# A change to a kernel

A Trainium2 kernel in raw Bass. Each change is traced through the code before it is run; then its result is given, and at the end why.

## The inputs

From the reference program:

~~~python
D_MODEL = 1024
BATCH = 1
SEQ = 256
DEPTH = 2
HEAD_DIM = 64
N_HEADS = D_MODEL // HEAD_DIM
MIX_WIDTH = N_HEADS * HEAD_DIM
N_MIXERS = 3
Q_BLOCK = 128
ROPE_THETA = 10000.0
EPS = 1e-6
NEG_INF = -1e30
BIG = 1e30
SCALE = HEAD_DIM ** -0.5
NSA_KV_HEADS = 4
NSA_CMP_LEN = 32
NSA_CMP_STRIDE = 16
NSA_SLC_LEN = 64
NSA_TOPK = 16
NSA_WINDOW = 512
NSA_Q_BLOCK = 64
A_IN = MIX_WIDTH + 6 * NSA_KV_HEADS * HEAD_DIM + 3 * N_HEADS + MIX_WIDTH
SWA_KV_HEADS = 2
SWA_WINDOW = 128
B_IN = MIX_WIDTH + 2 * SWA_KV_HEADS * HEAD_DIM + MIX_WIDTH
C_IN = 3 * MIX_WIDTH + N_HEADS + MIX_WIDTH
DEPTH_2 = 1
CHUNK = 64
N_META = 16
QBLK = 128
SB_HEADS = 8
SB_HEAD_DIM = D_MODEL // SB_HEADS
DF_HEADS = 8
DF_HEAD_DIM = D_MODEL // (2 * DF_HEADS)
SB_W = SB_HEADS * SB_HEAD_DIM
DF_QK_W = DF_HEADS * 2 * DF_HEAD_DIM
DF_V_W = DF_HEADS * 2 * DF_HEAD_DIM
IN_W = 3 * SB_W + 2 * DF_QK_W + DF_V_W
D_FF = -(-(8 * D_MODEL) // (3 * 256)) * 256
_drawn_inputs = setup_inputs
def setup_inputs(seed=0):
    out = dict(first_inputs(seed))
    for name, value in second_inputs(seed + 1).items():
        if name != "x":
            out[name + "_2"] = value
    return out
def setup_inputs(seed=0):
    import zlib
    import numpy as np
    out = dict(_drawn_inputs(seed))
    spreads = {}
    factors = {'norm_gains': 6.056,
     'a_q_gain': 8.0,
     'a_k_gain': 8.0,
     'a_cmp_pos': 3.177,
     'b_q_gain': 8.0,
     'b_k_gain': 8.0,
     'b_sinks': 64.0,
     'b_gate_2': 22.488,
     'lam_q1_2': 24.248,
     'subln_g_2': 71.064,
     'meta_2': 8.0,
     'norm_mix_g_2': 8.0,
     'w_gate_2': 4.451,
     'lam_k1_2': 7.657,
     'lam_q2_2': 8.0,
     'lam_k2_2': 8.0,
     'w_br_sb_2': 5.866,
     'norm_ffn_g_2': 8.0,
     'w_ffn_gate_2': 3.647,
     'w_ffn_up_2': 3.422,
     'w_ffn_down_2': 3.42}
    for name, (base, spread) in spreads.items():
        noise = np.random.default_rng([zlib.crc32(name.encode()), seed]).standard_normal(out[name].shape)
        drawn = base * np.exp(spread * noise) if base else spread * noise
        out[name] = jnp.asarray(drawn.astype(out[name].dtype))
    for name, factor in factors.items():
        out[name] = (out[name] * factor).astype(out[name].dtype)
    return out
~~~

## The kernel

This version passes the check below. Parts that the changes do not touch are left out, as marked.

~~~python
from contextlib import ExitStack
import numpy as np
import concourse.bass as bass
from concourse import mybir
F = mybir.dt.float32
R = mybir.dt.float32r
B16 = mybir.dt.bfloat16
I32 = mybir.dt.int32
ACT = mybir.ActivationFunctionType
ALU = mybir.AluOpType
X = mybir.AxisListType.X
P = 128
D = 1024
# ... lines 14 to 16 left out
NH = 16
# ... lines 18 to 55 left out
def weight_plan(w):
    chunks = []
    first = {}
    count = [0]
    def add(name, view, a, b, subs, how):
        if name not in first:
            first[name] = count[0]
        chunks.append((view, a, b, subs, how, count[0]))
        count[0] += subs
# ... lines 65 to 117 left out
    return chunks, first, count[0]
def program(nc, io, out):
# ... lines 120 to 124 left out
    with ExitStack() as ctx:
# ... lines 126 to 138 left out
        xn = sb("xn", [P, 2 * D])
# ... lines 140 to 149 left out
        ps = [pairs[i // 2][:, i % 2, :] for i in range(8)]
        S = {}
        for name in (
# ... lines 153 to 159 left out
            "s_ready s_max p_exp p_fac p_ready pt_ps pt_sb pt_dve pv z_t z_free og_ready ot_ps ot_hi ot_lo x_new "
# ... lines 161 to 190 left out
        w1 = xn[:, :].rearrange("p (k l n) -> p k l n", k=2, l=16)
# ... lines 192 to 257 left out
            return ringed[ring_at[s] - RING] + 1 if ring_at[s] >= RING else 0
        def split(ring, s):
            _, a, b = rawsub(s)
            if s in AHEAD:
                i = AHEAD.index(s) % 2
                t = (o2_hi if ring is w_hi else o2_lo)[:, 4 * i:4 * i + 4, :].rearrange("p a n -> p (a n)")
                return t[:, 0:a * b].rearrange("p (a b) -> p a b", a=a)
            if s == first["a_gl"]:
                lo = 0 if ring is w_hi else 48
                return w_hi[:, ring_at[s] % RING, 0:2 * a * b].rearrange("p (a b) -> p a b", a=a)[:, :, lo:lo + b]
            return ring[:, ring_at[s] % RING, 0:a * b].rearrange("p (a b) -> p a b", a=a)
        def zb_log(hh):
            return tmp[:, 384 * hh:384 * hh + (384 if hh < 4 else T)]
        ZB = (3, 4, 6, 7, 5)
        SKB = (0, 1, 2, 0, 1, 2, 0, 2)
        def tok(part, kt):
            return (h_hi, h_lo)[part][:, kt, 0:2 * COL[1]].rearrange("p (a b) -> p a b", b=COL[1])[:, :, 0:P]
        def both_parts(kt):
            return h[:, :, kt, 0:2 * COL[1]].rearrange("p i (a b) -> p i a b", b=COL[1])[:, :, :, 0:P]
        def bc(ap, shape, at):
            return ap.unsqueeze(at).broadcast_to(shape)
        ctx.enter_context(nc.allow_low_precision(reason="float32r halves of exact splits"))
        block = ctx.enter_context(nc.Block())
        JOBS = [(qt, (a, a + 1), brs) for a in range(0, NH, 2) for qt, brs in ((1, (0,)), (1, (1,)), (0, (0, 1)))]
        JQ = 6
        LAG = 3
        J4 = 4
        NJ = len(JOBS)
        WIDE = [(qt, tuple(range(b, b + n))) for a in range(0, NH, 8) for qt, b, n in ((1, a, 4), (1, a + 4, 4), (0, a, 8))]
        LAGW = 2
# ... lines 288 to 294 stand in the diff
            return pairs[1 - j % 2]
        def quad_at(j):
            q, r = divmod(j - JQ - LAG - 1, JQ)
            return q if r == 0 and 0 <= q < 4 else None
        def quads_after(j):
            return (2 * (j // 3), 2 * (j // 3) + 1) if 0 <= j < len(WIDE) and j % 3 == 2 else ()
        def pt_done(j):
            return ("pt_dve", j // 3 + 1) if j % 3 == 2 else ("pt_sb", j + 1 - (j + 1) // 3)
        def pt_wide(j, u):
            return NJ - NJ // 3 + 2 * j + u + 1
# ... lines 305 to 310 stand in the diff
            xd = io["x"].rearrange("b (t p) d -> p (b t) d", p=P)
            sp.dma_start(xres[:, 0, :], xd[:, 0, :]).then_inc(S["ld_x0"], 16)
            def rows(dst, src):
                sp.dma_start(dst, src).then_inc(S["ld_rows"], 16)
            def weights(n):
                view, a, b, subs, how, s0 = chunks[n]
                if n >= RAW:
                    sp.wait_ge(S["lo_ready"], chunks[n - RAW][5] + chunks[n - RAW][3])
                sp.dma_start(raw[:, n % RAW, 0:a * b].rearrange("p (a b) -> p a b", a=a), view).then_inc(S[f"raw{n % RAW}"], 16)
            first_view = chunks[0][0]
            sp.dma_start(raw[:, 0, 0:SLOT].rearrange("p (a b) -> p a b", a=2), first_view[:, 0:2]).then_inc(S["raw_first"], 16)
            sp.dma_start(raw[:, 0, SLOT:2 * SLOT].rearrange("p (a b) -> p a b", a=2), first_view[:, 2:4]).then_inc(S["raw0"], 16)
            sp.dma_start(xres[:, 1, :], xd[:, 1, :]).then_inc(S["ld_x1"], 16)
            weights(1)
            for i, v in enumerate((io["a_q_gain"], None, io["b_q_gain"], io["b_k_gain"])):
                if v is None:
                    sp.dma_start(gb[:, 1:4, :], io["a_k_gain"].partition_broadcast(P)[:, 0]).then_inc(S["ld_gb"], 16)
                else:
                    j = (0, 0, 4, 5)[i]
                    sp.dma_start(gb[:, j, :], v.partition_broadcast(P)[:, 0]).then_inc(S["ld_gb"], 16)
            weights(2)
            rows(rows_in[0:8], io["norm_mix_g"].rearrange("l (a p) -> (l a) p", p=P))
            rows(rows_in[8:24], io["b_gate"].rearrange("l (a p) -> (l a) p", p=P))
            rows(rows_in[24:56], io["a_cmp_pos"].rearrange("o k (a b) d -> (o k a) (b d)", b=2))
            sp.dma_start(ar[:, 0:G_END], io["c_stage"]).then_inc(S["ld_stage"], 16)
            sp.dma_start(sink, io["b_sinks"].partition_broadcast(P)[:, 0]).then_inc(S["ld_misc"], 16)
            sp.dma_start(sub_g[:, :], io["subln_g"].partition_broadcast(P)[:, 0]).then_inc(S["ld_misc"], 16)
            sp.dma_start(w2, io["a_cmp_w2"].rearrange("o k a n -> (o k a) n")).then_inc(S["ld_w2"], 16)
            for n in range(3, 5):
                weights(n)
# ... lines 341 to 360 left out
        def _(pe):
# ... lines 362 to 412 left out
            def norm_transposes(n, tt):
                for half in range(2):
                    pe.wait_ge(S["n_xn"], 4 * n + 2 * tt + half + 1)
                    for j in range(4):
                        a = D * tt + P * (4 * half + j)
                        last = nc.tensor.transpose(ps[4 + 2 * tt + half][:, P * j:P * j + P], xn[:, a:a + P], ident)
# ... lines 419 to 447 left out
            def head_transposes(e0, phase, srcs):
                for e, src in enumerate(srcs, e0):
                    if e >= (4 if phase else 8):
                        pe.wait_ge(S["tq_dve"], 12 if phase else e - 7)
                    for j, t in enumerate(src):
                        last = nc.tensor.transpose(tbank(phase, e)[:, P * j:P * j + P], t, ident)
                    last.then_inc(S["tq_ps"], 1)
            def q_tiles(tt):
                return [[qr[:, tt, P * k:P * k + P] for k in range(4 * half, 4 * half + 4)] for half in range(2)]
            def q_half(tt, half):
                return [[qr[:, tt, P * k:P * k + P] for k in range(4 * half, 4 * half + 4)]]
            def k_tiles(i, groups):
                return [[kd[i][:, tt, g].rearrange("p u d -> p (u d)") for g in range(groups)] for tt in range(2)]
            def z_tiles(phase, z0, a, b):
                for f in range(a, b):
                    if f >= 2 and not (phase and 3 <= f < 5):
                        pe.wait_ge(S["z_free"], 8 * phase + f - 1)
                    fm_tile(z0 + f, hq(0), hq(1), z_bank(phase, f)[:, 0:T])
            def attention(z0):
                def scores(j):
                    qt, heads, brs = JOBS[j]
                    w = P * (qt + 1)
                    wide = w * len(brs)
                    r = j - J4
                    if r in (0, 1):
                        pe.wait_ge(S["z_free"], 7 + r)
                    elif j >= 2:
                        pe.wait_ge(S["p_exp"], j - 1 if r < 0 else j - 3)
                    b = score_bank(j)
                    rows = b[:, :].rearrange("p (r n) -> p r n", n=w)
                    nb = 4 // (qt + 1)
                    mm(rows[:, :, w - P:w], tri, bc(far, [P, nb, P], 1), start=True, stop=True)
                    for k in (k_hi, k_lo):
                        for i, h in enumerate(heads):
                            last = mm(b[:, wide * i:wide * i + wide], q_st[:, h // 2, h % 2, P * qt:P * qt + P],
# ... lines 483 to 489 stand in the diff
                        sem, count = pt_done(j - 2)
                        pe.wait_ge(S[sem], count)
                    for i in range(4):
                        last = nc.tensor.transpose(ps[4 + j % 2][:, P * i:P * i + P], tmp[:, 512 * (j % 3) + P * i:512 * (j % 3) + P * i + P], ident)
# ... lines 494 to 500 stand in the diff
                    last.then_inc(S["cm_pt"], 1)
                def compressed_values(quad):
                    pw = pcT.rearrange("p (t h n) -> p t h n", t=2, h=2)
                    for f in (2 * quad, 2 * quad + 1):
                        half = f // 4
                        last = mm(ps[6 + quad % 2][:, T * (f % 2):T * (f % 2) + T], vblk[half][:, P * (f % 4):P * (f % 4) + P], pw[:, :, half, :],
                           start=quad > 0 and f % 2 == 0, stop=True, skip_group_check=quad == 0 or f % 2 == 1)
                    return last
                def pv(j):
                    qt, heads, brs = JOBS[j]
                    quad = j // JQ
                    sem, count = pt_done(j)
                    pe.wait_ge(S[sem], count)
                    if j % JQ == 0 and quad >= 2:
                        pe.wait_ge(S["og_ready"], quad - 1)
                    if quad and j % JQ == 0:
                        compressed_values(quad)
                    for br in brs:
                        for kt in range(qt + 1):
                            for i, h in enumerate(heads):
                                lo, c = 64 * (h % 2), T * (h // 2 % 2) + P * qt
# ... lines 522 to 528 stand in the diff
                        last = compressed_values(0)
                    last.then_inc(S["pv"], 1)
                for j in range(NJ + LAG + 1):
                    if j < NJ:
# ... lines 533 to 543 stand in the diff
                def scores(j):
                    qt, heads = WIDE[j]
                    w = P * (qt + 1)
                    if j == 0:
                        pe.wait_ge(S["rp_free"], 16)
                    elif j == 1:
                        pe.wait_ge(S["z_free"], 11)
                    else:
                        pe.wait_ge(S["p_exp"], NJ + 2 * j - 2)
                    b = score_banks(j)
                    nb = 4 // (qt + 1)
                    for u in range(2):
                        rows = b[:, u, :].rearrange("p (r n) -> p r n", n=w)
                        mm(rows[:, :, w - P:w], tri, bc(far, [P, nb, P], 1), start=True, stop=True)
                        if qt:
                            mm(rows[:, :, 0:P], not_after, bc(far, [P, nb, P], 1), start=False, stop=False, skip_group_check=True)
                    for q, k in ((o2_hi, k_hi), (o2_lo, k_hi), (o2_hi, k_lo)):
                        for i in range(len(heads) // 2):
                            for u in range(2):
                                h, a = heads[2 * i + u], 64 * u
                                last = mm(b[:, u, w * i:w * i + w], q[a:a + 64, h // 2, P * qt:P * qt + P],
                                          k[a:a + 64, h // 8, 0, 0:w], start=False, stop=k is k_lo, skip_group_check=True)
                    last.then_inc(S["s_ready"], 1)
                def transposes(j):
                    if j == 0:
                        pe.wait_ge(S["m_mt"], 1)
                    for u in range(2):
                        pe.wait_ge(S["p_ready"], NJ + 2 * j + u + 1)
                        if j:
                            pe.wait_ge(S["pt_sb"], pt_wide(j - 1, u))
                        for i in range(4):
                            last = nc.tensor.transpose(ps[4 + u][:, P * i:P * i + P], p_buf[j % 3][:, 512 * u + P * i:512 * u + P * i + P], ident)
                        last.then_inc(S["pt_ps"], 1)
                def meta_transposes():
                    pe.wait_ge(S["tq_dve"], 14)
                    pe.wait_ge(S["m_n"], 1)
                    for k in range(KT):
                        last = nc.tensor.transpose(ps[5][:, META * k:META * k + META], meta_in[:, P * k:P * k + P], ident[0:META, 0:META])
                    last.then_inc(S["m_ps"], 1)
                def pv(j):
                    qt, heads = WIDE[j]
# ... lines 585 to 591 stand in the diff
                        for kt in range(qt + 1):
                            for u in range(2):
                                h = heads[2 * i + u]
                                lo, c = 64 * u, T * (h // 2 % 2) + P * qt
                                g = h // 8
                                a = 1024 * (j % 2) + 512 * u + P * (i * (qt + 1) + kt)
                                last = mm(ps[6 + h // 4 % 2][lo:lo + 64, c:c + P], vv[0][:, kt, 64 * g:64 * g + 64], xn[:, a:a + P],
                                          start=kt == 0, stop=kt == qt)
                    last.then_inc(S["pv"], 1)
                for j in range(n + LAGW + 1):
                    if j < n:
                        scores(j)
                    if j == 0:
                        z_tiles(1, z0, 3, 4)
# ... lines 606 to 622 stand in the diff
                    pe.wait_ge(S["ot_lo"], 4 + q + 1)
                weights_ready(s0 + q)
                for j in range(2):
                    last = tm_half(s0 + q, j, 2 * (q % 2) + j, hx(h_hi), hx(h_lo), (2, 3) if q < 2 else (0, 1), k_last=KT)
                last.then_inc(S["sub_used"], 1)
            def out_projection(n, ready, base, step, s0, x, hi_lo):
                th, tl = hi_lo
                for q in range(4):
                    if n == 2:
                        if q:
                            out_first(s0, q)
                        continue
                    if q < 2:
                        pe.wait_ge(S[ready], base + step * (q + 1))
                    elif n == 3:
                        pe.wait_ge(S["y_df"], 8)
                    weights_ready(s0 + q)
                    for j in range(2):
                        last = tm_half(s0 + q, j, 2 * (q % 2) + j, x(th), x(tl), (0, 1) if q < 2 else (2, 3), k_last=KT)
                    last.then_inc(S["sub_used"], 1)
                def rows(q, tt):
                    s = s0 + 4 + q
                    wh, wl = split(w_hi, s), split(w_lo, s)
                    for j in range(2):
                        kt = 4 + 2 * (q % 2) + j
                        last = three(ps[2 * (q // 2) + tt][:, :], x(th)(kt)[tt], x(tl)(kt)[tt], wh[:, j, :], wl[:, j, :], False, kt == KT - 1)
                    return last
                for q in range(4):
                    if q < 2:
# ... lines 652 to 700 left out
            z_tiles(0, za, 0, 1)
# ... lines 702 to 713 left out
            z_tiles(0, za, 1, 2)
            pe.wait_ge(S["rp_out"], 6)
            head_transposes(8, 0, k_tiles(2, 4))
            z_tiles(0, za, 2, 3)
# ... lines 718 to 726 left out
            z_tiles(0, za, 3, 4)
            pe.wait_ge(S["cm_k"], 1)
            nc.tensor.transpose(ps[3][:, 256:320], kcd, ident[0:64, 0:64]).then_inc(S["cm_ps3"], 1)
            z_tiles(0, za, 4, 5)
# ... lines 731 to 737 left out
            pe.wait_ge(S["z_free"], 4)
# ... lines 739 to 755 left out
            z_tiles(1, first["b_z"], 0, 1)
# ... lines 757 to 760 left out
            z_tiles(1, first["b_z"], 1, 3)
# ... lines 762 to 844 left out
            def z_meta_values(quad):
                pe.wait_ge(S["zb_a"], 5 * quad + 5)
                for hh in range(4):
                    a, k = MP * hh, P * (4 * quad + hh)
                    mm(ps[ZB[hh]][:, 0:T], sv[a:a + MP, 2, k:k + P], xn[a:a + MP, 1536:1792], start=True, stop=False)
            def z_values(quad, hh):
# ... lines 851 to 854 left out
                mm(o[:, P:T], vh[:, 1], xn[:, c + T:c + 384], start=False, stop=False, skip_group_check=True)
                mm(o[:, 0:T], vh[:, 0], xn[:, c:c + T], start=False, stop=True).then_inc(S["zb_o"], 1)
# ... lines 857 to 914 left out
            def d_transposes(h):
# ... lines 916 to 919 left out
                wm = xn[:, 1408 + T * (h % 2):1408 + T * (h % 2) + T]
# ... lines 921 to 924 left out
            def d_pv(h):
# ... lines 926 to 928 left out
                wt = xn[:, 640 * (h % 2):640 * (h % 2) + 640]
# ... lines 930 to 1036 left out
        def _(act):
            nxt = [0]
            A = nc.scalar.activation
            def split_hi_to(n):
                while nxt[0] < min(n, NSUB):
# ... lines 1042 to 1049 left out
                    nc.scalar.copy(split(w_hi, s), rawsub(s)[0]).then_inc(S["hi_ready"], 1)
# ... lines 1051 to 1059 left out
            def norm_hi(n, tt):
                for half in range(2):
                    act.wait_ge(S["n_tr"], 4 * n + 2 * tt + half + 1)
                    nc.scalar.copy(h_hi[:, 4 * half:4 * half + 4, COL[tt]:COL[tt] + P], ps[4 + 2 * tt + half][:, :].rearrange("p (a n) -> p a n", a=4))\
# ... lines 1064 to 1074 left out
            def head_item(done, bank, nq, v_dst, v_src, nth, free_need):
                act.wait_ge(S["sub_used"], done)
                if v_dst is not None:
                    i = nc.scalar.copy(v_dst, v_src)
# ... lines 1079 to 1085 left out
            def c_copy(e, i, tt):
                act.wait_ge(S["tq_ps"], e + 1)
                b = tbank(0, e)[:, :].rearrange("p (g n) -> p g n", g=4)
                nc.scalar.copy(kT[i][0:64, 0:4, P * tt:P * tt + P], b[0:64]).then_inc(S["act"], 1)
                if tt == 0:
                    nc.scalar.copy(kT[i][64:P, 0:4, 0:P - 1], b[64:P, :, 1:P]).then_inc(S["tq_c"], 1)
                else:
                    nc.scalar.copy(kT[i][64:P, 0:4, P - 1:T - 1], b[64:P, :, 0:P]).then_inc(S["tq_c"], 1)
            def q_hi(e, tt, half):
                act.wait_ge(S["tq_ps"], e + 1)
                b = tbank(0, e)[:, :].rearrange("p (a n) -> p a n", a=4)
                for u, (lo, inc) in enumerate(((0, "act"), (64, "tq_hi"))):
                    nc.scalar.copy(q_st[lo:lo + 64, 4 * half:4 * half + 4, u, P * tt:P * tt + P], b[lo:lo + 64]).then_inc(S[inc], 1)
            def q_hi_wide(e, tt, half):
                act.wait_ge(S["tq_ps"], 12 + e + 1)
                nc.scalar.copy(o2_hi[:, 4 * half:4 * half + 4, P * tt:P * tt + P], tbank(1, e)[:, :].rearrange("p (a n) -> p a n", a=4))\
                    .then_inc(S["tq_hi"], 1)
            def key_hi(e, phase, br, tt, groups):
                act.wait_ge(S["tq_ps"], 12 * phase + e + 1)
                b = tbank(phase, e)[:, 0:P * groups].rearrange("p (a n) -> p a n", a=groups)
                nc.scalar.copy(k_hi[:, 0:groups, br, P * tt:P * tt + P], b).then_inc(S["tq_hi"], 1)
            def z_tanh(phase, z0, f):
                act.wait_ge(S["sub_used"], z0 + f + 1)
                A(zs[:, f, :], z_bank(phase, f)[:, 0:T], ACT.Tanh, scale=0.5).then_inc(S["z_t"], 1)
            def output_hi(phase, q):
                act.wait_ge(S["og_ready"], 4 * phase + q + 1)
                for f in (2 * q, 2 * q + 1):
                    nc.scalar.copy(tok(0, f),
                                   og[:, f, :].rearrange("p (a b) -> p a b", b=P)).then_inc(S["ot_hi" if f % 2 else "act"], 1)
            def attention(z0):
                for j in range(NJ + LAG + 2):
                    if 1 <= j <= 2:
                        z_tanh(0, z0, 5 + j)
# ... lines 1119 to 1128 stand in the diff
                        act.wait_ge(S["s_max"], j + 1)
                        if j >= 3:
                            act.wait_ge(S["pt_ps"], j - 2)
                        c = 4 * (j % 8)
                        b, t = score_bank(j), tmp[:, 512 * (j % 3):512 * (j % 3) + 512]
                        for i in range(4 // (qt + 1)):
                            A(t[:, w * i:w * i + w], b[:, w * i:w * i + w], ACT.Exp, bias=nmax[:, c + i:c + i + 1], accum_out=sums[:, c + i:c + i + 1])\
                                .then_inc(S["p_exp" if i == 4 // (qt + 1) - 1 else "act"], 1)
                    if j == 1:
                        act.wait_ge(S["cm_sub"], 1)
                        A(pc, pc, ACT.Exp).then_inc(S["cm_exp"], 1)
                    q = quad_at(j)
                    if q is not None:
                        output_hi(0, q)
                    split_hi_to(z0 + z_done(j) + RING)
# ... lines 1144 to 1151 stand in the diff
                            act.wait_ge(S["pt_ps"], NJ + 2 * v + u + 1)
                            if v >= 2 and u == 0:
                                act.wait_ge(S["pv"], NJ + v - 1)
                            nc.scalar.copy(xn[:, 1024 * (v % 2) + 512 * u:1024 * (v % 2) + 512 * u + 512], ps[4 + u]).then_inc(S["pt_sb"], 1)
                    if j < n:
                        qt, heads = WIDE[j]
                        w = P * (qt + 1)
                        nb = 4 // (qt + 1)
                        act.wait_ge(S["s_max"], NJ + j + 1)
                        if j >= 3:
                            act.wait_ge(S["pt_ps"], NJ + 2 * j - 4)
                        c = 8 * (j % 4)
                        b, t = score_banks(j), p_buf[j % 3]
                        A(facs[:, 32 + c:32 + c + 2 * nb], facs[:, 32 + c:32 + c + 2 * nb], ACT.Exp).then_inc(S["act"], 1)
                        for u in range(2):
                            for i in range(nb):
                                r = c + nb * u + i
                                A(t[:, 512 * u + w * i:512 * u + w * i + w], b[:, u, w * i:w * i + w], ACT.Exp, bias=nmax[:, r:r + 1],
                                  accum_out=sums[:, r:r + 1]).then_inc(S["p_exp" if i == nb - 1 else "act"], 1)
                    if j == 0:
                        z_tanh(1, z0, 3)
                        for i in range(2):
                            q_hi_wide(4 + i, i, 1)
                    for q in quads_after(j - LAGW - 2):
                        output_hi(1, q)
                    split_hi_to(z0 + z_done_wide(j) + RING)
            def out_hi(th):
                for i in range(4):
                    tt, half = i // 2, i % 2
                    act.wait_ge(S["ot_ps"], i + 1)
                    nc.scalar.copy(th[:, 4 * half:4 * half + 4, P * tt:P * tt + P],
# ... lines 1183 to 1218 left out
            nc.scalar.copy(gl_raw, ps[2][0:96, 0:T]).then_inc(S["gl_raw"], 1)
# ... lines 1220 to 1223 left out
            z_tanh(0, za, 0)
# ... lines 1225 to 1231 left out
            z_tanh(0, za, 1)
# ... lines 1233 to 1235 left out
            z_tanh(0, za, 2)
# ... lines 1237 to 1239 left out
            for f in range(3, 6):
                z_tanh(0, za, f)
# ... lines 1242 to 1260 left out
            z_tanh(1, base, 0)
# ... lines 1262 to 1264 left out
            z_tanh(1, base, 1)
            split_hi_to(base + 2 + RING)
            z_tanh(1, base, 2)
# ... lines 1268 to 1270 left out
            for j in range(2):
                split_hi_to(first["sv"] + 4 * j + 4 + RING - 1)
                act.wait_ge(S["sub_used"], first["sv"] + 4 * j + 4)
                for i in range(3):
                    nc.scalar.copy(sv[:, i, 512 * j:512 * j + 512], ps[(0, 4)[j] + i][:, :]).then_inc(S["sv_free"], 1)
# ... lines 1276 to 1291 left out
            def softplus_hi(quad, hh):
                act.wait_ge(S["zb_sp"], 5 * quad + hh + 1)
                l = zb_log(hh)
                nc.scalar.copy(o2_hi[:, :, :].rearrange("p a n -> p (a n)")[:, 384 * hh:384 * hh + l.shape[-1]], l).then_inc(S["zb_hi"], 1)
            def z_weights(quad, hh):
                act.wait_ge(S["zb_la"], 5 * quad + hh + 1)
                a = xn[:, 384 * hh:384 * hh + (384 if hh < 4 else T)]
                A(a, a, ACT.Exp).then_inc(S["zb_a"], 1)
            def z_out_hi(quad, hh):
                act.wait_ge(S["zb_o"], 4 * quad + hh + 1)
                nc.scalar.copy(o1_hi[:, 4 * quad + hh, :], ps[ZB[hh]][:, 0:T]).then_inc(S["zb_ohi"], 1)
# ... lines 1303 to 1359 left out
            def df_squares(h):
                act.wait_ge(S["d_o"], h + 1)
                for tt in range(2):
# ... lines 1363 to 1365 left out
                    A(xn[:, 1280:1280 + P], odf[:, tt, P * h:P * h + P], ACT.Square, accum_out=osd[:, n:n + 1]).then_inc(S["odn_sq"], 1)
# ... lines 1367 to 1388 left out
            for f in range(9):
                if f < 8:
                    split_hi_to(first["br_df"] + f + RING)
                if f >= 1:
                    act.wait_ge(S["y_df"], f)
                    nc.scalar.copy(o1_hi[:, f - 1, :], merged[:, f - 1, :]).then_inc(S["mg_hi"], 1)
# ... lines 1395 to 1403 left out
            for p in range(2, FFP):
                split_hi_to(s + 1 + RING)
                act.wait_ge(S["sub_used"], s + 2)
                nc.scalar.copy(tmp[:, 0:512].rearrange("p (f n) -> p f n", f=2), pairs[0][:, :, T:2 * T]).then_inc(S["f_c"], 1)
# ... lines 1408 to 1411 left out
                if p == 2:
                    for half in range(2):
                        act.wait_ge(S["f_tr"], half + 1)
                        nc.scalar.copy(a_hi[:, 512 * half:512 * half + 512], ps[4 + half][:, :]).then_inc(S["f_hi"], 1)
                split_hi_to(s + 3 + RING)
                act.wait_ge(S["sub_used"], s + 4)
                nc.scalar.copy(tmp[:, 512:1024].rearrange("p (f n) -> p f n", f=2), pairs[1][:, :, T:2 * T]).then_inc(S["f_c"], 1)
                act.wait_ge(S["f_a"], 2 * p + 2)
                act.wait_ge(S["sub_used"], s + 6 if p == 2 else s)
                nc.scalar.copy(a_hi[:, 512 * (p % 2):512 * (p % 2) + 512], ffa[:, 2 + p % 2, :]).then_inc(S["f_hi"], 1)
# ... lines 1422 to 1424 left out
            for tt in range(2):
                for half in range(2):
                    act.wait_ge(S["x_new"], 13 + 2 * tt + half)
                    A(xn[:, D * tt + 512 * half:D * tt + 512 * half + 512], xres[:, tt, 512 * half:512 * half + 512], ACT.Square, scale=float(D) ** -0.5,
# ... lines 1429 to 1436 left out
        def _(dve):
# ... lines 1438 to 1462 left out
            def norm_apply(n, tt):
# ... lines 1464 to 1471 left out
                for half in range(2):
                    a = 512 * half
                    gain = gain_row[:, a:a + 512] if n else ps[2 + half][:, :]
                    V.scalar_tensor_tensor(out=xn[:, D * tt + a:D * tt + a + 512], in0=xres[:, tt, a:a + 512], scalar=st_rs[:, c:c + 1],
# ... lines 1476 to 1510 left out
            def key_lo(e, phase, br, tt, groups):
                dve.wait_ge(S["tq_hi"], 8 + e + 1 if phase else e - 3)
                b = tbank(phase, e)[:, 0:P * groups].rearrange("p (a n) -> p a n", a=groups)
# ... lines 1514 to 1527 left out
            def z_gate(phase, f):
                dve.wait_ge(S["z_t"], 8 * phase + f + 1)
                V.scalar_tensor_tensor(out=zs[:, f, :], in0=zs[:, f, :], scalar=1.0, in1=z_bank(phase, f)[:, 0:T], op0=ALU.add, op1=ALU.mult)\
                    .then_inc(S["z_free"], 1)
# ... lines 1532 to 1534 left out
                V.tensor_tensor(g, o, zs[:, 2 * q:2 * q + 2, :], ALU.mult).then_inc(S["og_ready"], 1)
            def output_lo(phase, q):
                dve.wait_ge(S["ot_hi"], 4 * phase + q + 1)
# ... lines 1538 to 1541 left out
            def attention(z0):
# ... lines 1543 to 1548 left out
                def factors(j):
                    qt, heads, brs = JOBS[j]
                    nb, c = 4 // (qt + 1), 4 * (j % 8)
                    dve.wait_ge(S["p_exp"], j + 1)
                    f, sm_ = facs[:, c:c + nb], sums[:, c:c + nb]
                    h = heads[0]
                    link(V.reciprocal(f, sm_))
                    fv = f.rearrange("p (h b) -> p h b", b=len(brs))
                    V.tensor_tensor(fv, fv, gate[:, qt, 1 + brs[0]:2 + brs[-1], h:h + 2].rearrange("p b h -> p h b"), ALU.mult).then_inc(S["p_fac"], 1)
                pcv = pc.rearrange("p (h c) -> p h c", c=16)
                def compressed_sums():
                    dve.wait_ge(S["cm_s"], 1)
                    for qt in range(2):
                        hi_s, lo_s = (ps[4 + qt][:, :].rearrange("p (h i c) -> p h i c", h=NH, i=2)[:, :, i] for i in range(2))
                        o = pc[:, T * qt:T * qt + T].rearrange("p (h c) -> p h c", c=16)
                        link(V.tensor_tensor(o, hi_s, bc(cst[:, C_CB + 16 * qt:C_CB + 16 * qt + 16], [P, 16, 16], 1), ALU.add))
                        link(V.tensor_tensor(o, o, lo_s, ALU.add))
                def compressed_shift():
                    link(V.tensor_reduce(cmx, pcv, X, ALU.max))
                    V.tensor_tensor(pcv, pcv, bc(cmx, [P, 32, 16], 2), ALU.subtract).then_inc(S["cm_sub"], 1)
                def compressed_factors():
                    dve.wait_ge(S["cm_exp"], 1)
                    link(V.tensor_reduce(csum, pcv, X, ALU.add))
                    link(V.reciprocal(cf0, csum))
                    link(V.tensor_tensor(cf0.rearrange("p (t h) -> p t h", t=2), cf0.rearrange("p (t h) -> p t h", t=2), gate[:, :, 0, :], ALU.mult))
                def compressed_weights():
                    for qt in range(2):
                        link(V.tensor_tensor(pc[:, T * qt:T * qt + T].rearrange("p (h c) -> p h c", c=16), pc[:, T * qt:T * qt + T].rearrange("p (h c) -> p h c", c=16),
                                             bc(cst[:, C_CM + 16 * qt:C_CM + 16 * qt + 16], [P, 16, 16], 1), ALU.mult))
                    V.tensor_tensor(pcv, pcv, bc(cf0, [P, 32, 16], 2), ALU.mult).then_inc(S["cm_p"], 1)
                for j in range(NJ + LAG + 3):
                    if j < NJ:
                        maxima(j)
                    if 1 <= j <= NJ:
                        factors(j - 1)
                    if 1 <= j <= 2:
# ... lines 1585 to 1598 stand in the diff
                            dve.wait_ge(S["z_free"], 8)
                        dve.wait_ge(S["pv"], JQ * (q + 1))
                        gated(q)
                    q = quad_at(j - 1)
                    if q is not None:
                        output_lo(0, q)
                    split_lo_to(z0 + z_done(j - 1) + RING)
            def wide_attention(z0):
                n = len(WIDE)
                def maxima(j):
                    qt, heads = WIDE[j]
                    nb, c = 4 // (qt + 1), 8 * (j % 4)
                    dve.wait_ge(S["s_ready"], NJ + j + 1)
                    m = nmax[:, c:c + 2 * nb]
                    h = heads[0]
                    by = lambda t: t[:, h:h + 2 * nb].rearrange("p (r u) -> p u r", u=2)
                    of = lambda t: t.rearrange("p (u r) -> p u r", u=2)
                    link(V.tensor_reduce(m, score_banks(j)[:, :, :].rearrange("p u (r n) -> p (u r) n", r=nb), X, ALU.max, negate=True))
                    link(V.tensor_tensor(of(m), of(m), by(nsink), ALU.min))
                    V.tensor_tensor(of(facs[:, 32 + c:32 + c + 2 * nb]), of(m), by(sink), ALU.add).then_inc(S["s_max"], 1)
                def factors(j):
                    qt, heads = WIDE[j]
                    nb, c = 4 // (qt + 1), 8 * (j % 4)
                    dve.wait_ge(S["p_exp"], NJ + 2 * j + 2)
                    f, sm_ = facs[:, c:c + 2 * nb], sums[:, c:c + 2 * nb]
# ... lines 1624 to 1635 stand in the diff
                            q_lo_wide(4 + i, i, 1)
                        dve.wait_ge(S["m_rstd"], 1)
                        V.tensor_scalar(meta_in, meta_in, m_st[:, 2:3], None, ALU.mult).then_inc(S["m_n"], 1)
                    if j == 1:
                        meta_tokens()
                    for q in quads_after(j - LAGW - 2):
                        output_lo(1, q)
                    if j == n:
                        meta_halves()
                    for q in quads_after(j - LAGW - 1):
                        dve.wait_ge(S["pv"], NJ + j - LAGW)
                        gated(q)
                    split_lo_to(z0 + z_done_wide(j - 1) + RING)
            def out_lo(th, tl):
                for i in range(4):
                    tt, half = i // 2, i % 2
                    dve.wait_ge(S["ot_hi"], 8 + i + 1)
                    V.tensor_tensor(tl[:, 4 * half:4 * half + 4, P * tt:P * tt + P], ps[4 + i][:, :].rearrange("p (a n) -> p a n", a=4),
                                    th[:, 4 * half:4 * half + 4, P * tt:P * tt + P].bitcast(F), ALU.subtract).then_inc(S["ot_lo"], 1)
            def residual(n, s0, tt, half):
                if tt == 0:
                    dve.wait_ge(S["o_ps"], 2 * n - 2 + half + 1)
                else:
                    dve.wait_ge(S["sub_used"], s0 + 6 + 2 * half)
                xx = xres[:, tt, 512 * half:512 * half + 512]
                V.scalar_tensor_tensor(out=xx, in0=ps[2 * half + tt][:, :], scalar=0.5, in1=xx, op0=ALU.mult, op1=ALU.add)\
                    .then_inc(S["x_new"], 1)
            def norm_stage(n, s0):
                split_lo_to(s0 + 10)
                residual(n, s0, 0, 0)
# ... lines 1666 to 1753 left out
            z_gate(0, 0)
# ... lines 1755 to 1770 left out
            z_gate(0, 1)
# ... lines 1772 to 1779 left out
            z_gate(0, 2)
# ... lines 1781 to 1790 left out
            z_gate(0, 3)
# ... lines 1792 to 1795 left out
            z_gate(0, 4)
            split_lo_to(za + 9)
            z_gate(0, 5)
# ... lines 1799 to 1815 left out
            z_gate(1, 0)
# ... lines 1817 to 1821 left out
            z_gate(1, 1)
            split_lo_to(base + 2 + RING)
            z_gate(1, 2)
# ... lines 1825 to 1854 left out
            def softplus(quad, hh):
# ... lines 1856 to 1859 left out
                V.scalar_tensor_tensor(out=xn[:, 384 * hh:384 * hh + w], in0=b[:, 0:w], scalar=0.0, in1=l, op0=ALU.min, op1=ALU.subtract)\
# ... lines 1861 to 1868 left out
            def z_log_weights(quad, hh):
                w = 384 if hh < 4 else T
                dve.wait_ge(S["zb_r"], 5 * quad + hh + 1)
                V.tensor_tensor(xn[:, 384 * hh:384 * hh + w], xn[:, 384 * hh:384 * hh + w], ps[ZB[hh]][:, 0:w], ALU.add).then_inc(S["zb_la"], 1)
# ... lines 1873 to 1964 left out
            for h in range(10):
                if h >= 8:
                    split_lo_to(first["br_sb"] + h - 5)
                if h < 8:
# ... lines 1969 to 1985 left out
                    V.tensor_scalar(xn[:, 1408 + T * (h % 2):1408 + T * (h % 2) + T].rearrange("p (a r n) -> p a r n", a=2, n=META),
                                    bc(metas, [P, 2, 8, META], 2), 0.25, None, ALU.mult).then_inc(S["d_w"], 1)
                if 1 <= h <= 8:
# ... lines 1989 to 1992 left out
                    V.tensor_copy(xn[:, 640 * (v % 2):640 * (v % 2) + 384], ps[4][:, 0:384]).then_inc(S["d_wt"], 1)
                    V.tensor_copy(xn[:, 640 * (v % 2) + 384:640 * (v % 2) + 640], ps[5][:, 0:T]).then_inc(S["d_wt"], 1)
# ... lines 1995 to 2089 left out
        def _(pool):
            G = nc.gpsimd
            def rstd(dst, var, wait, count, done):
                pool.wait_ge(S[wait], count)
# ... lines 2094 to 2117 left out
            def weigh_wide():
                for j, (qt, heads) in enumerate(WIDE):
                    nb, c = 4 // (qt + 1), 8 * (j % 4)
                    pool.wait_ge(S["p_fac"], NJ + j + 1)
# ... lines 2122 to 2124 left out
            def load_gain(n, row, wait, count):
                pool.wait_ge(S[wait], count)
# ... lines 2127 to 2139 left out
            load_gain(1, io["norm_gains"][1:2, :], "pv", 24)
# ... lines 2141 to 2147 left out
            load_gain(2, io["norm_mix_g"], "pv", 30)
# ... lines 2149 to 2197 left out
~~~

## The check

Each version is built for the chip and then run in the instruction-level simulator with its race detector on. The run must end, and the outputs must be finite and agree with the reference within bounds. A version can fail by a data race, a semaphore race, a deadlock, NaN or inf, wrong values, a read of memory that it has not written, or a refusal by the build. The simulator fills memory that was never written with NaN and refuses most reads of bytes that still belong to an earlier tile.

## Change 1, to the kernel above

~~~diff
--- before.py
+++ after.py
@@ -288,7 +288,7 @@
         def z_done(j):
             return 5 + min(max(j - 7, 0) // 3, 3)
         def z_done_wide(j):
-            return 3 + min(max(j + 1, 0), 5)
+            return 3 + min(max(j + 1, 0), 5 if j > len(WIDE) else 4)
         def score_bank(j):
             return ps[2 + j % 2 if j < J4 else (j - J4) % 4]
         def score_banks(j):
@@ -305,6 +305,8 @@
         def tbank(phase, e):
             return ps[(6, 7, 4, 5, 4, 5)[e] if phase else (0, 1, 2, 3, 6, 7, 4, 5, 6, 7, 4, 5)[e]]
         def z_bank(phase, f):
+            if phase and f == 7:
+                return ps[2]
             return ps[6 + f % 2 if phase and f >= 3 else f % 2]
         @block.sync
         def _(sp):
@@ -483,7 +485,7 @@
                                       k[:, h // 4, brs[0]:brs[-1] + 1, 0:w], start=False, stop=k is k_lo, skip_group_check=True)
                     last.then_inc(S["s_ready"], 1)
                 def transposes(j):
-                    if j == 3:
+                    if j == 5:
                         pe.wait_ge(S["cm_ptsb"], 1)
                     pe.wait_ge(S["p_ready"], j + 1)
                     if j >= 2:
@@ -494,7 +496,7 @@
                     last.then_inc(S["pt_ps"], 1)
                 def compressed_weights():
                     pe.wait_ge(S["cm_p"], 1)
-                    sem, count = pt_done(1)
+                    sem, count = pt_done(3)
                     pe.wait_ge(S[sem], count)
                     for j in range(4):
                         last = nc.tensor.transpose(ps[5][:, P * j:P * j + P], pc[:, P * j:P * j + P], ident)
@@ -522,7 +524,7 @@
                                 g = h // 4
                                 a = P * ((i * len(brs) + br - brs[0]) * (qt + 1) + kt)
                                 last = mm(ps[6 + quad % 2][lo:lo + 64, c:c + P], vv[br][:, kt, 64 * g:64 * g + 64],
-                                          xn[:, 512 * (j % 2) + a:512 * (j % 2) + a + P],
+                                          xn[:, 512 * (j % 4) + a:512 * (j % 4) + a + P],
                                           start=j == 0 and kt == 0, stop=br == 1 and kt == qt, skip_group_check=True)
                     if j == JQ - 1:
                         pe.wait_ge(S["cm_ptsb"], 1)
@@ -533,11 +535,12 @@
                         scores(j)
                     if j < 2:
                         z_tiles(0, z0, 6 + j, 7 + j)
-                    if j == 5:
+                    if j == 7:
                         compressed_weights()
                     if 0 <= j - LAG < NJ:
                         transposes(j - LAG)
-                    if j > LAG:
+                    if j > LAG and (j - LAG) % 2 == 0:
+                        pv(j - LAG - 2)
                         pv(j - LAG - 1)
             def wide_attention(z0, s_out):
                 n = len(WIDE)
@@ -585,7 +588,7 @@
                     quad = heads[0] // 4
                     pe.wait_ge(S["pt_sb"], pt_wide(j, 1))
                     if j < 2:
-                        pe.wait_ge(S["z_free"], 15 + j)
+                        pe.wait_ge(S["z_free"], 15 - j)
                     elif qt and quad >= 2:
                         pe.wait_ge(S["og_ready"], 4 + quad - 1)
                     for i in range(len(heads) // 2):
@@ -606,17 +609,20 @@
                         for tt in range(2):
                             pe.wait_ge(S["rp_out"], 13 + tt)
                             head_transposes(4 + tt, 1, q_half(tt, 1))
-                    if j < 4:
+                    if j < 3:
                         z_tiles(1, z0, 4 + j, 5 + j)
                     if j == 1:
                         meta_transposes()
                     if 0 <= j - LAGW < n:
                         transposes(j - LAGW)
                     if j == n + LAGW:
-                        pe.wait_ge(S["p_exp"], NJ + 2 * n - 2)
+                        pe.wait_ge(S["z_free"], 16)
                         out_first(s_out, 0)
                     if j > LAGW:
                         pv(j - LAGW - 1)
+                    if j == n:
+                        pe.wait_ge(S["p_exp"], NJ + 2 * n - 2)
+                        z_tiles(1, z0, 7, 8)
                 pe.wait_ge(S["p_exp"], NJ + 2 * n)
             def out_first(s0, q):
                 if q < 2:
@@ -1119,10 +1125,10 @@
                     v = j - LAG
                     if 0 <= v < NJ and v % 3 != 2:
                         act.wait_ge(S["pt_ps"], v + 1)
-                        if v >= 2:
-                            act.wait_ge(S["pv"], v - 1)
-                        k = v % 2
-                        nc.scalar.copy(xn[:, 512 * k:512 * k + 512], ps[4 + k][:, :]).then_inc(S["pt_sb"], 1)
+                        if v >= 4:
+                            act.wait_ge(S["pv"], v - 3)
+                        k = v % 4
+                        nc.scalar.copy(xn[:, 512 * k:512 * k + 512], ps[4 + v % 2][:, :]).then_inc(S["pt_sb"], 1)
                     if j < NJ:
                         qt, heads, brs = JOBS[j]
                         w = P * (qt + 1)
@@ -1144,8 +1150,10 @@
             def wide_attention(z0):
                 n = len(WIDE)
                 for j in range(n + LAGW + 3):
-                    if 1 <= j < 5:
+                    if 1 <= j < 4:
                         z_tanh(1, z0, 3 + j)
+                    if j == n + 1:
+                        z_tanh(1, z0, 7)
                     v = j - LAGW
                     if 0 <= v < n:
                         for u in range(2):
@@ -1585,14 +1593,15 @@
                         z_gate(0, 5 + j)
                     if j < 4:
                         (compressed_sums, compressed_shift, compressed_factors, compressed_weights)[j]()
-                    if j == 5:
+                    if j == 7:
                         dve.wait_ge(S["cm_pt"], 1)
                         V.tensor_copy(pcT, ps[5][:, :]).then_inc(S["cm_ptsb"], 1)
                     v = j - LAG
                     if 0 <= v < NJ and v % 3 == 2:
                         dve.wait_ge(S["pt_ps"], v + 1)
-                        dve.wait_ge(S["pv"], v - 1)
-                        V.tensor_copy(xn[:, 512 * (v % 2):512 * (v % 2) + 512], ps[4 + v % 2][:, :]).then_inc(S["pt_dve"], 1)
+                        if v >= 4:
+                            dve.wait_ge(S["pv"], v - 3)
+                        V.tensor_copy(xn[:, 512 * (v % 4):512 * (v % 4) + 512], ps[4 + v % 2][:, :]).then_inc(S["pt_dve"], 1)
                     q = quad_at(j)
                     if q is not None:
                         if q == 0:
@@ -1624,12 +1633,15 @@
                     link(V.tensor_tensor(f, facs[:, 32 + c:32 + c + 2 * nb], sm_, ALU.add))
                     V.reciprocal(f, f).then_inc(S["p_fac"], 1)
                 for j in range(n + LAGW + 3):
+                    if 4 <= j <= n:
+                        factors(j - 1)
                     if j < n:
                         maxima(j)
-                    if 1 <= j <= n:
+                    if 1 <= j < 4:
                         factors(j - 1)
-                    if 1 <= j < 5:
                         z_gate(1, 3 + j)
+                    if j == n + 1:
+                        z_gate(1, 7)
                     if j == 0:
                         z_gate(1, 3)
                         for i in range(2):
~~~

### Trace

1. Hunks in order.
 - `z_done_wide`: cap 4 until j > len(WIDE)=6, then 5.
 - `z_bank(1,7)`: ps[2] instead of ps[7].
 - PE `transposes`: `cm_ptsb` wait moves from j==3 to j==5.
 - PE `compressed_weights`: `pt_done(3)` replaces `pt_done(1)`; it writes ps[5].
 - PE `pv`: reads xn slot j%4 instead of j%2.
 - PE loop: compressed_weights at j==7; pv issued in pairs.
 - Wide `pv`: `z_free` wait 15-j.
 - Wide PE loop: z tile 7 moves from j=3 to j==n, after pv; out_first waits `z_free` 16.
 - ACT and DVE: xn slots of four, `pv` wait v-3; z tanh/gate 7 moved to j==n+1; DVE `pcT` copy at j==7; factors order changed.

2. PE pairing. NJ=24, LAG=3, loop j=0..27. The pv call needs j>3 and j-3 even: j=5 gives pv(0), pv(1); j=7 gives pv(2), pv(3); j=27 gives pv(22), pv(23). All 24 run once, in order. Transposes run for j=3..26.

3. `pt_done` values: v=0 gives pt_sb 1, v=1 pt_sb 2, v=2 pt_dve 1, v=3 pt_sb 4-1=3, v=4 pt_sb 4, v=5 pt_dve 2. These match increments from ACT (v%3 != 2) and DVE.

4. Can the compressed path cycle? At PE j=7: scores(7), compressed_weights (waits cm_p 1, pt_sb 3), transposes(4), pv(2), pv(3). Earlier, transposes(3) at j=6 wrote ps[5], and its copy at v=3 is in ACT iteration j=6. Before that copy ACT needs pv >= v-3 only if v>=4, so none. pt_sb 3 arrives. cm_p comes from DVE j=3. DVE iteration 7 waits cm_pt 1, which PE's j=7 gives. Before that in DVE: maxima(7) needs s_ready 8 (PE scores(7), before compressed_weights), factors(6) needs p_exp 7.

5. Does DVE j=7 reach the `pcT` copy before v=4's work? v=4 is ACT's (4%3=1). ACT j=7 waits pt_ps 5, given by PE transposes(4) at j=7, after compressed_weights. It then waits pv 1, given at PE j=5. ps[4] is used by transposes(4), and ps[5] by the compressed result; transposes(5) at PE j=8 waits cm_ptsb 1, which closes the overwrite of ps[5]. transposes(5) also waits pt_done(3), already met.

6. Is ps[5] free for compressed_weights before transposes(3)'s copy? The wait pt_sb>=3 is exactly v=3's copy. ps[4] and ps[5] also hold compressed scores read by `compressed_sums` at DVE j=0, cm_s related. transposes(0) writes ps[4] and transposes(1) ps[5] at PE j=3,4, as before; those orders are unchanged. pcT is first read by `compressed_values(0)` in pv(5), after its `cm_ptsb` wait. pv(5) is at PE j=9; DVE gives cm_ptsb at its j=7. Fine.

7. xn slots: v writes slot v%4; the prior occupant is v-4, and its pv completion is count v-3. Run v=4: pv 1. v=5 (DVE): pv 2, given at PE j=5. v=23: pv 20. PE progress: the copy of v needs transposes(v) at PE j=v+3, and pv(v-4) at PE j at most v+2 (v=5: pv(1) at j=5; v=7: pv(3) at j=7; v=6: pv(2) at j=7, and transposes(6) is j=9). No cycle. Is xn wide enough? Slots to 2048 columns, xn has 2*1024 columns. Exactly fits.

8. What else lives in xn's upper half then? `w1 = xn[...]` spans all of xn as the compression weights viewed p k l n: 2·16·n = 2048, n=64. Previously slots 0 and 1 (columns 0..1023) held the k=0 half; now slots 2 and 3 use k=1's half. Its PE readers feed the compressed keys; `cm_k` precedes z tile 4, and values use similarly. The w1 reads must finish before v=2's DVE copy. That copy waits pt_ps 3, incremented on PE behind everything issued earlier. The first-norm transposes also read all of xn before. PE matmuls complete in program order per the Trainium skill's tensor engine page, so PE readers of w1 issued before the attention loop are complete. If w1 is read inside the region before attention, DVE's write is ordered. `vblk` and `pcT` placements are on omitted lines.

9. Score-bank and other PSUM hazards from delayed pv. quad banks ps[6 + quad%2]: pv(0) start; j%JQ==0 and quad>=2 waits og_ready quad-1. pv(12) waits og_ready 1; gated(0) occurs on DVE at quad_at. `quad_at(j)`: j-6-3-1 = j-10, so q=0 at j=10, q=1 at 16, q=2 at 22, q=3 at 28 (r==0, q<4). DVE j range goes to NJ+LAG+3=30, so 0..29, ACT to 28. DVE j=10 waits pv 6: pv(5) at PE j=9. OK. DVE j=16: pv 12: pv(11), j-3-1=11 gives j=15 (15-3=12 even), OK. j=22: pv(17) at PE j=21, and j=28 needs pv(23) at PE j=27. All are at odd PE j, consistent.

10. pv(12) is issued at PE j-3-2=12, j=17, needing og_ready 1 from DVE j=10. DVE j=10 depends on PE j≤10 for scores. v=8 on DVE j=11. Fine. ps[6], ps[7] holding z gate in phase 0: z_bank(0,f)=f%2, so no clash; score banks are 0..3.

11. Ordering between ACT's and PE's waits: ACT exp(j) waits pt_ps j-2 to reuse tmp[j%3]; pt_ps j-2 comes at PE j'=j. PE j: scores(j), then transposes(j-3) gives pt_ps j-2. transposes(j-3) waits p_ready j-2 (pool weights of job j-3) and pt_done(j-5). At ACT j, copy v=j-3 waits pt_ps j-2 too. At PE j=7, compressed_weights waits for pt_sb 3 from ACT j=6, no cycle. PE scores(j) waits p_exp j-3 from j=6 on; fine.

12. Wide part: does the old xn occupancy conflict with its start? ACT wide copy v=0 writes columns 0..1023, v=1 writes 1024..2047; v>=2 waits pv NJ+v-1. v=0,1 have no pv wait, and must follow phase-0 pv reads. ACT's v=0 copy waits pt_ps NJ+1, PE transposes of the wide loop after all phase 0 pvs. Matmuls complete in order, so closed.

13. Wide z order. PE j=0: z tile 3; j=0,1,2: tiles 4,5,6; bank f%2+6 : 3→7, 4→6, 5→7, 6→6. fm_tile for f in 3..4 has no wait; f=5 waits z_free 8+4=12; f=6 waits 13; f=7 waits 14. Wide pv(0) runs at j=3, qt=1, heads 0-3, bank ps[6+0]=ps[6]; it needs z_gate 6 (bank 6) done: z_free count 8+7=15. Code waits 15. pv(1), heads 4-7, bank ps[7]: needs gate 5, count 14; code waits 14, already met. Correct.

14. Does z_free 15 arrive? DVE z_gate(1,6) at j=3; ACT z_tanh(6) at j=3, PE z tile 6 at j=2. DVE j=3: maxima(3) first, needing s_ready NJ+4 from PE scores(3), issued before pv(0) at PE j=3. Scores(3) waits p_exp NJ+4, i.e. job 1's two exps. ACT j=1 gives that. transposes(1) at PE j=3 waits p_ready NJ+4 and pt_sb for wide 0; ACT copies v=0 at j=2. DVE j=3 factors(2) needs p_exp NJ+6, which is ACT j=2. ACT j=3: z_tanh(6), then v=1 copies needing PE transposes(1). The transposes need p_ready of job 1, from pool after factors(1), DVE j=2. No cycle.

15. DVE for j=4..6: factors(j-1) before maxima(j). factors(3) needs p_exp NJ+8, ACT j=3: exp(3) needs s_max NJ+4 (DVE j=3) and pt_ps NJ+2 (PE j=2). ACT j=3's v=1 copies come before it and need PE j=3 transposes. Then DVE j=4 maxima. PE scores(4) waits p_exp NJ+6. Fine. factors(5) at j=6, and j<n false at 6. `facs` slots: c=8*(j%4), factors(3) in slot 3, maxima(4) in slot 0; the exp/pool reads of slot 0 by job 0 are ordered by p_exp and the pool's earlier use. maxima(4) overwrites nmax/facs+32 of slot 0, read by ACT exp(0), now further completed. The pool reads of the first 32 columns are hit by factors(4), an ordering this hunk leaves unaltered in sequence of factors.

16. z tile 7 at PE j=6=n: after transposes(4), pv(3), wait p_exp NJ+10 then z tile waits z_free 8+6=14. It writes ps[2]. `score_banks(j)` = pairs[1-j%2]: even j → pairs[1] = ps[2],ps[3]; odd → pairs[0]. Last use of ps[2] is job 4, j=4; exps complete at p_exp NJ+2*4+2=NJ+10. Code waits that: DVE maxima(4) precedes exp(4). Closed. ACT exp of job 5 uses pairs[0].

17. out_first(q<2) writes banks (2,3) at j==n+LAGW=8. Now waits z_free 16, the gate of tile 7 in ps[2]; ps[3] was freed at NJ+10, which PE already waited for at j=6. Old wait NJ+2n-2=NJ+10, same value. Closed for banks. Gate 16 comes from DVE j=7, tanh at ACT j=7.

18. DVE j=7: before z_gate 7, nothing from maxima. ACT j=7 v=5 copies come after z_tanh (printed before v). Tile 7 issued at PE j=6 requires ACT progress to j=5 (the v=3 copies). sub_used for tile 7: z_tanh waits z0+8. weights: fm_tile needs tile 7's split; ACT split_hi_to(z0+z_done_wide(j)+RING). z_done_wide(j): j=0 →4, 1→5, 2→6, 3→7, 4..6→7, 7→8. The weight split for sub z0+7 must exist when PE j=6 runs: split up to z0+7+RING covers it when RING≥1. Advancing the ring to z0+8+RING replaces tile 7's slot, done only at ACT j=7 after its tanh wait. DVE uses z_done_wide(j-1): at j=8 →8. Consistent.

19. Does the delayed ring starve PE? out_first(s_out,0) at PE j=8 needs sub s_out's split. s_out after z0+8: z0+8 is presumably s_out, covered at z0+7+RING for RING≥2. split_hi beyond for q later follow ACT j=7, DVE j=8. RING is left out; s_out's first sub lies near.

20. gated use of zs[7]: quads_after(j): j=2 →(0,1), j=5 →(2,3). DVE calls gated at j-3: j=5 → quads 0,1 and j=8 → quads 2,3. Quad 3 uses zs 6,7; z_gate(7) is DVE j=7, before. For same-engine data, gated waits pv later and z_gate increments z_free; in the old code z_gate 7 was at j=4. Does gated wait z_free? Phase 0 waits z_free 8 explicitly before `gated` when q==0 (race detector treats DVE RAW as needing a wait). In phase 1, gated(2) at j=8 waits pv NJ+6. PE's pv(5) at j=8: it comes after out_first, which waits z_free 16. So pv NJ+6 implies gate 7's completion transitively. Closed. For gated(0) and gated(1) at j=5: pv NJ+3, together they use zs 0..3; pv(0) waited z_free 15. Phase-0 q==0 wait of z_free 8 remains at j=10.

21. z_free monotonic order: gates 3,4,5,6,7 on DVE in order, so counts hold. `zs` 7 written by ACT tanh at j=7, after phase 0's gated(3) read at DVE j=28: z_tanh's sub_used implies later than before; less early than previously. pv(2), heads 0-7 quads 0,1 uses both banks; pv(1)/pv(0) are already gated by 14/15 on the in-order PE. pv(3), quad 2 (heads 8-11) waits og_ready 5: gated(0) at DVE j=5. PE pv(3) at j=6. DVE j=5: factors(4) needs exp(4), ACT j=4; maxima(5), PE j=5. Then gated waits pv NJ+3, PE j=5. Fine. Tile 7 behind pv(3) is thus reachable; pv(4) at PE j=7 waits og_ready 6, also DVE j=5.

22. Pool loads: load_gain(1) waits "pv" 24, (2) waits pv 30; the counts are unchanged. h halves read by z tile 7 at j=6, hq(0)/hq(1): does output_hi(1,q) overwrite h before it? `tok(part,kt)` writes into h_hi[:, kt, ...], with columns up to 2*COL[1]. ACT's output_hi(1, q) runs for quads_after(j-4): at j=6 → quads 0,1, writing tok(0,f), f=0..3. z tiles in phase 1 read hq, whose definition is left out. tok takes the first P of each COL[1]-wide stride; `norm_hi` writes the normalised h at COL[tt]:COL[tt]+P, and tok's a=0 and a=1 land at columns 0 and COL[1], width P: the same bytes if COL[0]=0.

23. Is hq the same memory as h_hi? Phase 0's z tiles 6 and 7 are done by PE j=1, before output_hi(0,0) at ACT j=10. Phase 1's norm result may sit in h_hi too, or, since phase 0 output_hi writes tok into it while b-phase shares the same normalised input, hq must be a form that survives: `z_tiles(1,...)` runs after phase 0 attention whose output_hi overwrote `tok` in h_hi for f=0..7. If both phases read one normalised h, hq would be disturbed. `hx(h_hi)` is separately used for out_projection. COL and hq are omitted; norm_hi(n) for a second norm could refill h. `x_new` 13+ in the last norm gives 4 per residual, so 3 residuals precede (attention a, attention b, mixer 2): norm 1 lies between phases and refills h_hi before b. Thus tile 7's reads in the wide phase use the refilled h_hi/h_lo.

24. So test the order: old tile 7 at PE j=3, before og_ready 5 could exist (pv(2), PE j=5). New tile 7 is at PE j=6, after pv(3). output_hi(1,0) in ACT j=6 waits only og_ready 5, produced by DVE j=5 after pv NJ+3 from PE j=5. ACT j=6: v=4 copies come first (j-2=4), waiting pt_ps NJ+2*4+u+1, i.e. transposes(4) at PE j=6, before z tile 7. Then j<n false, output_hi(1,0) and (1,1) write tok(0,0..3). Nothing printed makes ACT wait for tile 7; its z_tanh wait is at j=7. DVE output_lo at j=6 similarly waits only ot_hi 5.

25. Does PE's wait for p_exp NJ+10 help? No; that is met from ACT j=4. PE after transposes(4) still has pv(3), with 4 heads×kt matmuls, then 8 k-tiles of split matmuls reading h_hi and h_lo. pv(3) itself waits og_ready 5, which is the very event that lets ACT write tok(0,0). So write of h_hi[:,0..3] and read of h_hi by tile 7 are unordered, with overlap likely in time. This rests on hq resolving to h_hi's bytes; the naming hq beside tok/both_parts on `h`, and norm_hi writing h_hi, supports it.

26. Weighing: semaphores progress without a cycle, and xn slots, ps[2], ps[5] and z_free counts close. The open item is z tile 7 reading the normalised activations at PE j=6 while output_hi(1,0) and output_lo(1,0) overwrite the same h tiles. The forecast is a data race on h_hi in the wide attention; hq's body being left out limits certainty.

Verdict before the run: it fails with a data race (chance of passing: 30 in 100).

### Result

The version failed with a data race.

~~~text
RaceCondition: Single-core race (core 0)
WRITE(h) without proper synchronization with prior op READ(h) which is PE instruction #1554, but this WRITE is only synchronized with PE instructions through #1543.
Prior Instruction I-2162 :  PE Matmult out=[dt.float32@banks1_set:[[1024, 128], [1, 256]]] in=[dt.float32r@h_set:[[6656, 128], [160, 2], [1, 128]], dt.float32r@w_lo_set:[[4096, 128], [1, 128]]] start_tensor_calc=False stop_tensor_calc=False tile_size=(128, 128) tile_position=(0, 0) 
Current Instruction I-6547 : ACT TensorCopy wait:S[og_ready]>=5 out=[dt.float32r@h_set:[[6656, 128], [160, 2], [1, 128]]] in=[dt.float32@ar_set+4096:[[14848, 128], [1, 256]]]  update:S[act]++1
~~~

## Trying a fix

Steps 24 and 25 found this. The prior PE matmult reads `h` for tile 7; the ACT copy is `output_hi(1, 0)`, waiting only `og_ready` 5. A repair needs a tile 7 completion wait before it. The existing `z_tanh(1, z0, 7)` supplies one; DVE's `output_lo` follows through `ot_hi`.

~~~diff
--- before.py
+++ after.py
@@ -1153,5 +1153,5 @@
                     if 1 <= j < 4:
                         z_tanh(1, z0, 3 + j)
-                    if j == n + 1:
+                    if j == n:
                         z_tanh(1, z0, 7)
                     v = j - LAGW
~~~

At ACT j=6 the tanh waits for `sub_used` z0+8 before either `output_hi` copy, so the reads of tile 7 precede both parts' overwrites. PE reaches tile 7 on ACT's j=5 copies, DVE's j=5 `gated` and earlier splits, so no cycle appears. `z_t` and `z_free` counts stay in order. The remaining risk is a later fault hidden by the stop, such as the ring's left-out depth at `out_first`. Chance of passing: 83 in 100.

The patched version passed the check.

The run confirms that the moved tanh orders ACT's `output_hi` after tile 7, and shows no second fault; the patched version was not run on a chip. The patch cures the fault and keeps the change's moves, except that ACT's tanh of tile 7 stands in trip `n` and not in trip `n + 1`. It gives up an overlap: ACT's two `v = 4` copies in trip 6 now also wait for tile 7. A `sub_used` wait just before `output_hi` would leave them free; no run tested that. `RING` stays left out.

## Why change 1 failed

`og_ready` 5 follows `pv(2)` in PE trip 5, so it covers only PE reads issued before that. ACT's `v = 4` copies, ahead of `output_hi` in trip 6, wait for `transposes(4)`, which PE also issues before tile 7. Before the change tile 7 ran in PE trip 3 and was covered; in trip 6 it is not. The Trainium skill's architecture page says that engines synchronise only through semaphores, so a chip could read overwritten activations; not run.

The trace in hindsight. The forecast was right, and by the right cause. Steps 24 and 25 hold and decided it. Step 22's condition "if COL[0]=0" and step 23's inference that `hq` resolves to `h` rested on left-out lines; the message settles the second, showing stride 160 from offset 0 in `h`. Steps 8 (the readers of `w1`) and 19 (`RING`, `s_out`) also rest on left-out lines. The patched version keeps the four `xn` slots, the paired `pv` calls, the move of compressed weights and tile 7's place at `j == n`, and passes the simulator with them. Step 16's account of `ps[2]` fits the reported output bank.

To carry over. When a matmul is moved later in a PE stream, list the writers of its input buffers on other engines. For each writer that must follow the read, check that the last PE event it waits for, directly or through another engine, still comes after the moved read.
